# A change to a kernel

A Trainium2 kernel in raw Bass. Each change is traced through the code before it is run; then its result is given, and at the end why.

## The inputs

From the reference program:

~~~python
D_MODEL = 2048
BATCH = 1
SEQ = 256
DEPTH = 1
DEC_BATCH = 8
DEC_SEQ = 1
PAST_LEN = 2048
PAGE_SIZE = 128
N_HEADS = 8
HEAD_DIM = 64
V_DIM = 2 * HEAD_DIM
ATTN_QK_WIDTH = N_HEADS * 2 * HEAD_DIM
ATTN_V_WIDTH = N_HEADS * V_DIM
SSM_WIDTH = D_MODEL // 2
SSM_GROUP = 16
N_GROUPS = SSM_WIDTH // SSM_GROUP
STATE_DIM = 64
D_FF = 5504
CONV_W = 3
NUM_BUCKETS = 32
MAX_EXACT = NUM_BUCKETS // 2
MAX_DISTANCE = 128
Q_BLOCK = 128
LN_EPS = 1e-5
NEG_INF = -1e30
Q_END = ATTN_QK_WIDTH
K_END = 2 * ATTN_QK_WIDTH
V_END = K_END + ATTN_V_WIDTH
U_END = V_END + SSM_WIDTH
GA_END = U_END + D_MODEL
IN_WIDTH = GA_END + D_MODEL
kernel_name = 'diffattn_s5_gated_convffn_deepnorm_step'
~~~

The reference program's inputs, by name, type and shape:

~~~text
x_prompt: float32 [1, 256, 2048]
x_sample: float32 [8, 1, 2048]
cache_k: float32 [1, 160, 128, 8, 2, 64]
cache_v: float32 [1, 160, 128, 8, 128]
state_ssm_re: float32 [1, 8, 64, 64]
state_ssm_im: float32 [1, 8, 64, 64]
state_conv: float32 [1, 8, 2, 11008]
page_table: int32 [8, 16]
rel_bias: float32 [32, 8]
w_in: float32 [1, 2048, 8192]
lambda_q1: float32 [1, 64]
lambda_k1: float32 [1, 64]
lambda_q2: float32 [1, 64]
lambda_k2: float32 [1, 64]
subln_g: float32 [1, 128]
ssm_a_re: float32 [1, 64, 64]
ssm_a_im: float32 [1, 64, 64]
ssm_log_dt: float32 [1, 64]
ssm_b_re: float32 [1, 64, 64, 16]
ssm_b_im: float32 [1, 64, 64, 16]
ssm_c_re: float32 [1, 64, 16, 64]
ssm_c_im: float32 [1, 64, 16, 64]
ssm_d: float32 [1, 1024]
w_glu: float32 [1, 1024, 1024]
w_proj_attn: float32 [1, 1024, 2048]
w_proj_ssm: float32 [1, 1024, 2048]
w_out: float32 [1, 2048, 2048]
ln1_g: float32 [1, 2048]
ln1_b: float32 [1, 2048]
w_up: float32 [1, 2048, 11008]
conv_w: float32 [1, 3, 11008]
conv_b: float32 [1, 11008]
w_down: float32 [1, 5504, 2048]
ln2_g: float32 [1, 2048]
ln2_b: float32 [1, 2048]
~~~

## The kernel

This version passes the check below. Parts that the changes do not touch are left out, as marked.

~~~python
from contextlib import ExitStack
import numpy as np
import concourse.bass as bass
from concourse import mybir
ALU = mybir.AluOpType
ACT = mybir.ActivationFunctionType
AX = mybir.AxisListType
F32 = mybir.dt.float32
I32 = mybir.dt.int32
F32R = mybir.dt.float32r
P = 128
D = 2048
T = 256
B = 8
N = T + B
H = 8
HD = 64
PAGES = 16
POOL_PAGES = 160
KW = H * 2 * HD
SW = 1024
G = 64
S = 64
C = 16
# ... lines 25 to 27 left out
KT = D // P
HT = SW // P
NB = 32
SLOTS = 4
K_PLACES = 5
# ... lines 33 to 64 left out
def wait(eng, sem, value):
    if isinstance(value, int) and value <= 0:
        return
    eng.wait_ge(sem, value)
# ... lines 69 to 75 left out
    def wait(self, n=None):
        wait(self.eng, self.sem, self.base + (self.n if n is None else n))
    def enter(self, i, first, per):
        self.outer, self.per = self.base + self.n, per
# ... lines 80 to 84 left out
def in_pairs(kind, first, end):
    return [((kind, i), (kind, i + 1)) for i in range(first, end, 2)]
# ... lines 87 to 94 left out
GROUPS += in_pairs("g", 28, 30) + in_pairs("glu", 0, HT) + in_pairs("g", 30, 32)
SLOT_ORDER = [what for group in GROUPS for what in group]
SLOT = {what: n for n, what in enumerate(SLOT_ORDER)}
CHUNKS, CHUNK, FREED_BY = [], {}, []
for _group in GROUPS:
    _k_tiles = HT if _group[0][0] == "glu" else KT
    _n_chunks = _k_tiles * len(_group) // KT
    for _c in range(_n_chunks):
        CHUNK[_group[0], _c] = len(CHUNKS)
# ... lines 104 to 109 stand in the diff
    MAIL_ORDER += [("v_rows", _i), ("max_rows", _i), ("max", _i), ("sums", _i)] + ([("combine", _i - 1)] if _i else [])
    MAIL_ORDER += [("p_diff", _i)] + ([("k_rows", _i + 1)] if _i + 1 < H else [])
MAIL_ORDER += [("attention", H - 1), ("kv_sample", 0), ("combine", H - 1), ("prompt_states", 0), ("sample_states", 0)]
MAIL = {what: n for n, what in enumerate(MAIL_ORDER)}
# ... lines 114 to 119 left out
SPLIT_UP, SPLIT_DOWN = OUT - PROJ0, UP - PROJ0
def build(nc, a, out, scratch):
    with ExitStack() as ctx:
# ... lines 123 to 128 left out
        ring = sb("weight_ring", SLOTS * KT * P)
# ... lines 130 to 138 left out
        page_no = sb("page_numbers", B * PAGES, I32, rows=1)
        def overlay(*parts):
            with ExitStack() as stage:
                placed = [stage.enter_context(nc.sbuf_tensor(name, [P, cols], F32)) for name, cols in parts]
            return [t for t, (name, _) in zip(placed, parts) if not name.startswith("skip")]
        GATES = 2 * KT * N
        s_lo, m_hi, m_lo, a_hi, w_hi, a_lo, w_lo, s_hi = overlay(
            ("skip_x_gates", KT * N + GATES), ("ssm_lo", HT * N), ("skip1", 704), ("merged_hi", KT * N),
            ("merged_lo", KT * N), ("att_hi", HT * N), ("skip2", 888), ("weights_hi", 2 * KT * P), ("skip3", 32),
            ("att_lo", HT * N), ("skip4", HT * N), ("weights_lo", 2 * KT * P), ("ssm_hi", HT * N))
        h_hi, hid_hi, hid_lo, h_lo, late = overlay(
            ("h_hi", KT * N), ("hidden_hi", FT * N), ("hidden_lo", FT * N), ("skip5", 4136), ("h_lo", KT * N),
            ("skip_weights_lo", 2 * KT * P), ("ffn_scratch", 2144))
# ... lines 152 to 161 stand in the diff
            def cut(cols):
                at[0] += cols
                assert at[0] <= end, (at[0], end)
                return tensor[:, at[0] - cols:at[0]]
            return cut
        xt = work[:, 0:KT * N]
        gate = work[:, 4224:12672]
        k_all = work[:, 12672:14784]
        glu = work[:, 12672:14784]
        big = work[:, 15488:26840]
        v_pages = work[:, 15488:19584]
        q_b = [work[:, 19712 + 1024 * i:20736 + 1024 * i] for i in range(2)]
        BIAS = 23936
        bias = [work[:, BIAS + 256 * j:BIAS + 256 * (j + 1)] for j in range(2)]
        k_more = work[:, BIAS + 512:BIAS + 1536]
        mats = work[:, 26936:31032]
        att = work[:, 31064:33176]
        yg = work[:, 33176:35288]
        k_pages = work[:, 35288:39384]
        cut = cutter(work, 14784, 15488)
        o_rows, times, q_rows, xf = cut(256), cut(T), cut(P), cut(2 * PAIRS)
        cut = cutter(work, 21760, 23936)
        score = [cut(288) for _ in range(2)] + [work[:, 12384:12672]]
        s_sb, ax0, sums, w_new = cut(768), cut(512), cut(256), cut(64)
        qk_new, qk_smp = work[:, 19584:19648], work[:, 19648:19712]
        cut = cutter(work, 26048, 26936)
        v_t, v_rows, k_rows = [cut(T), work[:, BIAS + 1536:BIAS + 1792]], cut(T), cut(T)
        cut = cutter(work, 39384, 41496)
        tab = [cut(768) for _ in range(2)]
        p_diff_t = cut(384)
        cut = cutter(work, 41496, 42000)
# ... lines 193 to 202 stand in the diff
        xs_new, u_mask, y_mask = work[:, 19712:20224], work[:, 20224:20480], work[:, 20480:20736]
        xf_rows, xs_rows, kvs_rows = work[:, 20736:20992], work[:, 20992:21504], work[:, 21504:21760]
        gelu_t = work[:, 26936:29048]
        sq_prompt = work[:, 23936:25984]
        state_rows, par_rows, ln_rows = (work[:, 35288:37336], work[:, 37336:37848], work[:, 37848:38360])
        sq_sample, root_sample = times[:, 0:64], times[:, 64:128]
        mask4, signs, bias_nw = small[:, 320:324], small[:, 352:368], small[:, 432:496]
        bank = [ctx.enter_context(nc.psum_tensor(f"bank{i}", [P, 512], F32)) for i in range(8)]
        def chunk_weight(g, k, m):
            first = g % SLOTS * KT * P + (k * len(CHUNKS[g][0]) + m) * P
            return ring[:, first:first + P]
        def slot3(j, k0, k1):
            return ring[:, (j * KT + k0) * P:(j * KT + k1) * P].rearrange("p (k m) -> p k m", m=P)
        def rounded(t, k, width=N):
            return t[:, k * width:(k + 1) * width].bitcast(F32R)
        def weight(t, m, k):
# ... lines 219 to 236 stand in the diff
            return ring4[:, n % 4 * KW:(n % 4 + 1) * KW]
        def key_page(n):
            j = n % K_PLACES
            return k_more if j == 4 else k_pages[:, j * KW:(j + 1) * KW]
# ... lines 241 to 247 left out
        u3 = yg.rearrange("p (t n) -> p t n", t=HT)
        MT = mats.rearrange("p (t c) -> p t c", t=HT)
        fcut = cutter(late, 0, 2144)
        acc = [fcut(N) for _ in range(4)]
        th = [fcut(N) for _ in range(2)]
        up10 = fcut(2 * 10 * UP_PAIRS)
        up_rows = fcut(P)[0:2 * 10 * UP_PAIRS]
        lcut = cutter(work, 23936, 26048)
# ... lines 256 to 267 left out
        Y_CHUNKS = [(0, 0, 2), (0, 1, 3), (0, 2, 4), (1, 0, 1), (0, 3, 0), (1, 1, 7), (2, None, 6), (1, 2, 2), (1, 3, 3)]
# ... lines 269 to 272 left out
        ring_in = sems(*(f"weights_in{j}" for j in range(SLOTS)))
        k_in = sems(*(f"k_in{j}" for j in range(K_PLACES)))
# ... lines 275 to 282 left out
        rel_ready, const_ready, mt_zero, bpad_zero, times_ready = sems(
            "rel_ready", "constants_ready", "matrices_zeroed", "b_padding_zeroed", "times_ready")
        xs_tr, xs_copied, first_w_in = sems("x_sample_transposed", "x_sample_copied", "first_weights_in")
        xh_ready, xl_ready, zh_ready, zh_used, zl_ready = sems(
# ... lines 287 to 290 left out
        s5_tr, s5_used, s5_act, s5_dve = sems("s5_transposed", "s5_copied", "s5_act_steps", "s5_dve_steps")
        lam_exp, acc_zero = sems("lambda_exp", "pv_sums_zeroed")
        pool_c, dve_c, act_c = sems("pool_chain", "dve_chain", "act_chain")
        slot_done, z_read, zv_read = sems("m_tiles_done", "m_tiles_read_by_act", "m_tiles_read_by_dve")
# ... lines 295 to 332 left out
        def load_weights(eng, g):
            group, c = CHUNKS[g]
            w, col = weights_of(group[0])
            width, rows, j = P * len(group), KT * P // len(group), g % SLOTS
            eng.dma_start(ring[:, j * KT * P:(j + 1) * KT * P].rearrange("p (k m) -> p k m", m=width),
                          w[c * rows:(c + 1) * rows, col:col + width].rearrange("(k p) m -> p k m", p=P)
                          ).then_inc(ring_in[j], 16)
        @block.sync
        def _(sp):
            def load_slot(n, j, *parts, split=False):
                if split:
                    sp.wait_ge(wl_ready, n - SLOTS - PROJ0 + 1)
                else:
                    sp.wait_ge(slot_done, FREED_BY[len(CHUNKS) - SLOTS + j] + 1)
                k0 = 0
                for w, rows, col in parts:
                    src = w[0:rows, bass.ds(col, P)].rearrange("(k p) m -> p k m", p=P)
                    sp.dma_start(slot3(j, k0, k0 + rows // P), src).then_inc(ring_in[j], 16)
# ... lines 351 to 357 left out
            first = CHUNKS[0][0]
# ... lines 359 to 398 left out
            sp.dma_start(bass.AP(scratch.tensor, TOEP_AT, [[384, H], [1, 384]]), toep_rows[0:H, :]).then_inc(toep_out, 16)
# ... lines 400 to 407 left out
            def load_page(cache, n, place, arrived):
                at = sp.value_load(page_no[0:1, n:n + 1], min_val=0, max_val=POOL_PAGES - 1)
                sp.dma_start(place, cache[bass.ds(at, 1)].rearrange("o p k -> (o p) k")).then_inc(arrived, 16)
            def load_keys(b, p):
                n = PAGES * b + p
                wait(sp, k_free, 2 * (n - K_PLACES) + 2)
                load_page(ck, n, key_page(n), k_in[n % K_PLACES])
# ... lines 415 to 421 left out
            def store_rows(h, name, rows, stored):
                sp.wait_ge(mail_read, MAIL[name[0] + "_rows", h] + 1)
                sp.dma_start(out[name].rearrange("(c p) k -> p c k", p=P)[:, :, h * P:(h + 1) * P],
# ... lines 425 to 431 stand in the diff
            sp.dma_start(bass.AP(scratch.tensor, 0, [[P, H], [KW, B], [1, P]]), q_rows[0:64, :]).then_inc(q_out, 16)
            sp.wait_ge(q_out, 16)
            load_query(0)
# ... lines 435 to 444 stand in the diff
                             "N0", "N1", "V13", "N2", "N3", "N4"):
                    kind, p = what[0], int(what[1:]) if what[1:].isdigit() else 0
                    if kind == "K":
                        load_keys(i + 1, p)
                    elif kind == "N" and i + 2 < B:
                        load_keys(i + 2, p)
                    elif kind == "V" and (i or p > 3):
                        load_values(i, p)
                    elif kind == "P" and i:
                        load_values(i - 1, p)
                    elif kind == "Q" and i + 2 < B:
                        load_query(i + 2)
                    elif what == "Bias":
                        load_bias(i + 1)
                    elif what == "Sk":
                        store_rows(i, "k_prompt", k_rows, k_stored)
                    elif what == "Sv":
# ... lines 462 to 523 left out
            def load_down(i, o):
                k0, k1 = DOWN_PARTS[o % 3]
                j = (UP + o) % SLOTS
                sp.wait_ge(wl_ready, i * 12 + SPLIT_DOWN + o - SLOTS + 1)
                src = w_down[k0 * P:k1 * P, bass.ds(i * 4 * P + o // 3 * P, P)].rearrange("(k p) m -> p k m", p=P)
                sp.dma_start(slot3(j, 0, k1 - k0), src).then_inc(ring_in[j], 16)
# ... lines 530 to 538 left out
            for first, name in ((0, "ln2_g"), (32, "ln2_g"), (64, "ln2_b"), (96, "ln2_b")):
                for dst, c0 in ((late_par[first:first + 2, 0:1536], 0), (work[first:first + 2, 41216:41728], 1536)):
                    cols = dst.shape[1]
                    sp.dma_start(dst, a[name][:, c0:c0 + cols].to_broadcast([2, cols])).then_inc(rows_in2, 16)
# ... lines 543 to 559 left out
        def _(pool):
# ... lines 561 to 573 left out
            pool.memset(b_pad[:, :], 0.0).then_inc(bpad_zero, 1)
            pool.memset(MT[:, :, 256:512], 0.0).then_inc(mt_zero, 1)
            def fractions(n):
                turns, whole_turns, part = (tab[n % 2][:, k * 256:(k + 1) * 256] for k in range(3))
                pool.wait_ge(tv_ready, n + 1)
                ch.did(pool.tensor_scalar(whole_turns, turns, 1.5 * 2 ** 23, -1.5 * 2 ** 23, ALU.add, ALU.add))
                ch.wait()
                pool.tensor_tensor(part, turns, whole_turns, ALU.subtract).then_inc(tf_ready, 1)
            def products(b, p):
# ... lines 583 to 585 left out
                pool.wait_ge(k_in[n % K_PLACES], 16 * (n // K_PLACES + 1))
# ... lines 587 to 589 left out
            fractions(0)
            fractions(1)
            for p in range(PAGES):
                if p == 1:
# ... lines 594 to 602 stand in the diff
                        fractions(4 * i + 6)
                    if p == 5:
                        fractions(4 * i + 7)
                    if p == 11 and i + 2 < HT:
                        fractions(4 * i + 8)
                    if p == 14 and i + 2 < HT:
                        fractions(4 * i + 9)
# ... lines 610 to 614 left out
            def divide(k):
                if k == 0:
                    pool.wait_ge(first_centred, 1)
                elif k >= 4:
                    ch.wait(centred[k])
                pool.tensor_tensor(xtile(k), xtile(k), std_sb[0], ALU.mult).then_inc(norm_ready, 1)
            def h_low(k):
                pool.wait_ge(hn_ready, k + 1)
                cols = slice(k * N, (k + 1) * N)
                pool.tensor_tensor(h_lo[:, cols].bitcast(F32R), h_tmp[k % 4], h_hi[:, cols], ALU.subtract).then_inc(h_ready, 1)
# ... lines 625 to 640 left out
            pool.memset(work[:, 41216:41728], 0.0).then_inc(rows_zero, 1)
# ... lines 642 to 654 left out
        def _(pe):
# ... lines 656 to 663 left out
            def x_columns(j):
                pe.wait_ge(x_piece[j], 16)
                for k in range(4 * j, 4 * j + 4):
                    at = bank[(2, 3, 6, 7)[k % 4]]
# ... lines 668 to 690 left out
            def z_group(group, at={}):
                n, tiles = SLOT[group[0]], y_tiles if group[0][0] == "glu" else x_tiles
                per, step, done = KT // len(group), len(tiles) // 4, 0
                for c in range(len(tiles) // per):
                    g = CHUNK[group[0], c]
                    pe.wait_ge(ring_in[g % SLOTS], 16 * (g // SLOTS + 1))
                    for m in range(len(group)):
                        if c == 0:
                            wait(pe, z_read, n + m - 1)
                        for k in range(c * per, (c + 1) * per):
                            last = pe.matmul(bank[(n + m) % 2][:, 0:N], chunk_weight(g, k - c * per, m), tiles[k],
                                             start=(k == 0), stop=(k == len(tiles) - 1))
                            if k == len(tiles) - 1:
                                last.then_inc(slot_done, 1)
                            done += 1
                            if done % step == 0 and done // step in at:
                                at[done // step]()
            def z_groups(groups, at={}):
                first = 0
# ... lines 710 to 712 left out
            def z_tile(*group):
                z_group(group)
            def split_group(group, at={}):
                n, step = SLOT[group[0]], 0
                for c in range(2):
                    g = CHUNK[group[0], c]
                    pe.wait_ge(zh_ready, g - 1)
                    for m in range(2):
                        if c == 0:
                            wait(pe, z_read, n + m - 1)
                        for k in range(8):
                            w, dst = w_rounded(g)[:, k, m * P:(m + 1) * P].bitcast(F32R), bank[(n + m) % 2][:, 0:N]
                            pe.matmul(dst, w, x_rounded(8 * c + k), start=(c == 0 and k == 0), stop=False)
                            last = pe.matmul(dst, w, x_rest(8 * c + k), start=False, stop=False)
                        if m == 1:
                            last.then_inc(zh_used, 1)
                        step += 1
                        if step in at:
                            at[step]()
                    pe.wait_ge(zl_ready, g - 1)
                    for m in range(2):
                        for k in range(8):
                            last = pe.matmul(bank[(n + m) % 2][:, 0:N], w_rest(g)[:, k, m * P:(m + 1) * P].bitcast(F32R),
# ... lines 736 to 741 stand in the diff
            posted = [0]
            def post(what):
                assert MAIL[what] == posted[0], what
                wait(pe, mail_read, posted[0])
                posted[0] += 1
            def first_products(m, k0, k1):
                for k in range(k0, k1):
                    last = pe.matmul(bank[m][:, 0:N], chunk_weight(k // 8, k % 8, m), x_tiles[k], start=(k == 0), stop=(k == KT - 1))
                if k1 == KT:
                    last.then_inc(slot_done, 1)
# ... lines 752 to 763 left out
            pe.wait_ge(ring_in[0], 16)
# ... lines 765 to 768 left out
            pe.wait_ge(ring_in[1], 16)
# ... lines 770 to 787 left out
            def c_columns(k):
# ... lines 789 to 791 left out
                for t in range(2):
                    for r in range(2):
                        at = r * 1024 + (2 * k + t) * P
                        last = transpose(bank[4 + k][:, (2 * t + r) * P:(2 * t + r + 1) * P], c_rows[:, at:at + P])
                last.then_inc(s5_tr, 1)
            def scan_rows():
                pe.wait_ge(s5_dve, 3)
                pe.wait_ge(s5_used, 1)
# ... lines 800 to 805 left out
            def first_states():
                pe.wait_ge(s5_used, 2)
# ... lines 808 to 811 left out
            def b_columns(k):
                pe.wait_ge(s5_dve, 4)
                pe.wait_ge(s5_used, 3 + k)
                for t in range(2):
                    for r in range(2):
                        at = r * 1024 + (2 * k + t) * P
# ... lines 818 to 820 left out
            def bu(t, p):
                n = 4 * t + p
                if p == 0:
                    pe.wait_ge(s5_used, 10)
                    pe.wait_ge(z_read, SLOT["u", t] + 1)
# ... lines 826 to 831 left out
            def cx(t, p):
# ... lines 833 to 836 left out
                for r in range(2):
                    at = (2 + r) * P + 32 * p
# ... lines 839 to 841 left out
            def scores(h, blk, j):
# ... lines 843 to 845 left out
                elif blk:
                    pe.wait_ge(z_read, SLOT["k", h] + 1)
# ... lines 848 to 859 left out
            def values_to_rows(h):
                post(("v_rows", h))
                pe.wait_ge(z_read, SLOT["v", h] + 1)
# ... lines 863 to 898 left out
                        {2: first_states, 5: lambda: b_columns(0), 6: lambda: b_columns(1), 7: lambda: b_columns(2),
                         8: lambda: b_columns(3)})
            def query_rows():
# ... lines 902 to 908 stand in the diff
            bu(0, 2)
# ... lines 910 to 917 stand in the diff
                for j in range(2):
# ... lines 919 to 925 stand in the diff
                    pe.wait_ge(um_ready, 1)
                    pe.wait_ge(sc_read, 2 * (H - 1))
                for t in range(t0, t0 + 2):
# ... lines 929 to 942 left out
            def outputs_and_inputs(t, first):
                cx(t, first)
# ... lines 945 to 955 left out
            for i in range(H - 1):
                t, whole = i + 1, i + 2 < HT
# ... lines 958 to 962 left out
                at = {2: lambda: (values_to_rows(i), pages_pv(i - 1, 12, 13)),
# ... lines 964 to 1007 left out
            pe.wait_ge(xs_ready, 4 * HT)
# ... lines 1009 to 1045 left out
            def products(m, off, sums, width=N, between=None):
# ... lines 1047 to 1061 left out
                last.then_inc(slot_done, 1)
# ... lines 1063 to 1065 left out
            pe.wait_ge(z_read, PROJ0 - 1)
# ... lines 1067 to 1069 left out
            def proj(i):
                for j in range(4):
                    if j == 1:
                        pe.wait_ge(z_read, PROJ0)
# ... lines 1074 to 1170 left out
        def _(act):
            ch = Chain(act, act_c)
            def copy(dst, src, scale=1.0):
                return act.activation(dst, src, ACT.Copy, scale=scale)
            def row(k):
                return s5_rows[0:PAIRS, k * P:(k + 1) * P]
            for k in range(1, KT, 2):
                act.wait_ge(tr, k + 1)
                copy(xtile(k)[:, 0:T], bank[(2, 3, 6, 7)[k % 4]][:, 0:T]).then_inc(x_act, 1)
            def round_weights(g):
                act.wait_ge(ring_in[g % SLOTS], 16 * (g // SLOTS + 1))
# ... lines 1182 to 1187 stand in the diff
            act.wait_ge(xs_copied, 1)
            act.wait_ge(x_dve, KT // 2)
            act.wait_ge(x_act, KT // 2)
            for k in range(KT):
                copy(x_rounded(k), xtile(k)).then_inc(xh_ready, 1)
            round_weights(2)
            def evict(what):
                kind, i = what
                n = SLOT[what]
                src = bank[n % 2][:, 0:N]
                act.wait_ge(slot_done, n + 1)
                if kind == "q":
                    copy(head_of(att, i), src).then_inc(z_read, 1)
                elif kind == "k":
                    copy(head_of(k_all, i), src).then_inc(z_read, 1)
                elif kind == "u":
                    copy(head_of(yg, i), src).then_inc(z_read, 1)
                elif kind == "v":
                    wait(act, mail, MAIL["v_rows", i - 2] + 1 if i > 1 else 0)
                    copy(v_smp[:, 8 * i:8 * i + 8], src[:, T:N])
                    copy(v_t[i % 2], src[:, 0:T]).then_inc(z_read, 1)
                elif kind == "g":
                    act.activation(gate[:, i * N:(i + 1) * N], src, ACT.Tanh, scale=0.5).then_inc(z_read, 1)
                else:
                    act.activation(glu[:, i * N:(i + 1) * N], src, ACT.Tanh, scale=0.25).then_inc(z_read, 1)
                if n in FREES and FREES[n] + SLOTS < len(CHUNKS):
                    load_weights(act, FREES[n] + SLOTS)
# ... lines 1215 to 1219 left out
                act.wait_ge(mail, taken[0] + 1)
                taken[0] += 1
            def setup_copy(n, dst, src):
# ... lines 1223 to 1229 stand in the diff
                               ).then_inc(tv_ready, 1)
            def rotation(n):
                cos, neg_sin, sin = (tab[n % 2][:, k * 256:(k + 1) * 256] for k in range(3))
                act.wait_ge(tf_ready, n + 1)
                ch.did(act.activation(cos, sin, ACT.Abs))
                ch.did(act.activation(neg_sin, sin, ACT.Sin, scale=-TWO_PI_DOWN))
                ch.wait()
                act.activation(cos, cos, ACT.Sin, scale=-TWO_PI_DOWN, bias=small[:, 4:5])
                act.activation(sin, sin, ACT.Sin, scale=TWO_PI_DOWN).then_inc(tab_ready, 1)
            def final_states(n):
                act.wait_ge(xs_ready, n + 1)
                copy(xf.rearrange("p (r q) -> p r q", r=2)[:, :, n],
                     x_st[n % 2].rearrange("p (r n) -> p r n", r=2)[:, :, T - 1]).then_inc(xf_read, 1)
            def exps(h, blk):
                act.wait_ge(sc_read, 2 * h + (1 if blk else 2))
                first, width = (0, T) if blk else (512, P)
                for j in range(2):
                    k = 2 * (1 - blk) + j
                    cols = s_sb[:, first + j * width:first + (j + 1) * width]
# ... lines 1249 to 1254 left out
            def key_rows(h):
                take(("k_rows", h))
                wait(act, k_stored, 16 * h)
                copy(k_rows, bank[2][:, 0:T]).then_inc(mail_read, 1)
            def value_rows(h):
                take(("v_rows", h))
                wait(act, v_stored, 16 * h)
                copy(v_rows, bank[2][:, 0:T]).then_inc(mail_read, 1)
            def p_diff_copy(h):
                take(("p_diff", h))
                copy(p_diff_t, bank[2][:, 0:384]).then_inc(mail_read, 1)
            def attention(h):
                take(("attention", h))
                copy(head_of(att, h, T), bank[2][:, 0:T]).then_inc(mail_read, 1)
            def sums_copy(b):
                take(("sums", b))
                copy(sums[:, 32 * b:32 * b + 32], bank[2][:, 0:32]).then_inc(mail_read, 1)
# ... lines 1272 to 1275 left out
            def copy_sums(b):
                act.wait_ge(v_used, PAGES * (b + 1))
                wait(act, mail, MAIL["combine", b - 1] + 1 if b else 0)
                copy(o_rows, bank[5][:, 0:2 * P]).then_inc(o_copied, 1)
# ... lines 1280 to 1287 left out
            setup_copy(0, toep_rows[0:H, :], bank[4][0:H, 0:384])
            act.wait_ge(tr, KT + 2)
            for first, end in ((0, PAGES - 1), (PAGES - 1, PAGES)):
                far = bank[5][:, (first > 0) * H:(first > 0) * H + H]
                last = copy(bias_pg[:, first * 16:end * 16].rearrange("p (g h j) -> p g h j", h=H, j=2),
                            far.unsqueeze(1).unsqueeze(3).to_broadcast([P, end - first, H, 2]))
# ... lines 1294 to 1296 left out
            evict(("q", 2))
            evict(("q", 3))
            round_weights(5)
            round_weights(6)
            evict(("q", 4))
            evict(("q", 5))
            round_weights(7)
# ... lines 1304 to 1309 stand in the diff
            copy(qk_smp.rearrange("p (h b) -> p h b", h=H), att3[:, :, T:N]).then_inc(smp_ready, 1)
            turns(0)
            turns(1)
            take(("q_rows", 0))
            copy(q_rows[0:64, :], bank[2][0:64, 0:P], HD ** -0.5).then_inc(mail_read, 1)
            rotation(0)
            evict(("u", 0))
            rotation(1)
            final_states(0)
            turns(2)
            evict(("k", 0))
            final_states(1)
            turns(3)
            rotation(2)
            evict(("k", 1))
            rotation(3)
            final_states(2)
            turns(4)
            evict(("k", 2))
# ... lines 1329 to 1343 stand in the diff
                            bank[2 + 2 * j][:, 0:64].rearrange("p (h b) -> p h b", h=H), HD ** -0.5)
            last.then_inc(mail_read, 1)
            evict(("v", 0))
            key_rows(0)
            for i in range(H - 1):
                t, whole = i + 1, i + 2 < HT
                tiles = [what for group in ROUNDS[i] for what in group]
# ... lines 1351 to 1355 left out
                rotation(4 * t + 2)
                if not whole:
                    evict(tiles[0])
                turns(4 * t + 3)
                final_states(4 * t + 1)
                if whole:
                    evict(tiles[0])
# ... lines 1363 to 1393 left out
            act.wait_ge(y_ready, HT)
            act.wait_ge(ys_ready, 1)
            act.wait_ge(cs_done, HT // 2)
# ... lines 1397 to 1429 left out
            copy(conv_state[:, 30 * FT:32 * FT], bank[3][:, 8 * FT + 4 * KT:10 * FT + 4 * KT]).then_inc(late_read, 1)
            take(("kv_sample", 0))
            copy(kvs_rows[0:64, :], bank[2][0:64, 0:T]).then_inc(mail_read, 1)
            combined(B - 1)
            take(("prompt_states", 0))
            copy(xf_rows[0:PAIRS, :], bank[2][0:PAIRS, 0:2 * P]).then_inc(mail_read, 1)
            take(("sample_states", 0))
            copy(xs_rows, bank[2][:, :]).then_inc(mail_read, 1)
            def high(g, off, branch=False, k_tiles=KT):
                g, j = g + off // SLOTS, off % SLOTS
                base = 16 * (len(CHUNKS) // SLOTS)
                act.wait_ge(ring_in[j], (g + 1) * 32 + base if branch else (g + 1) * 16 + base + 16 * 4)
# ... lines 1442 to 1461 left out
            def deviation(ln):
# ... lines 1463 to 1465 left out
                if ln:
                    scaled_y(KT - 1)
                    copy(stats[0:64].bitcast(F32R), bank[7][0:64, 0:N], -1.0).then_inc(stats_hi, 1)
                else:
                    copy(mean_y[ln], bank[7][:, 0:N], -1.0).then_inc(mean_copied, 1)
# ... lines 1471 to 1498 left out
            def up_rows_copy(i, pairs):
                act.wait_ge(upt_done, i + 1)
                wait(act, upr_stored, 64 * i)
                copy(up_rows[0:20 * pairs], bank[4][0:20 * pairs, 0:P]).then_inc(upt_read, 1)
            first_tails = up10.rearrange("p (v r q) -> p v r q", v=2, q=UP_PAIRS)
            for t in range(2 * UP_PAIRS):
# ... lines 1505 to 1508 left out
                act.wait_ge(slot_done, OUT + t + 1)
                copy(w_cols[v], bank[t % 4][:, N:NW]).then_inc(wc_ready, 1)
# ... lines 1511 to 1517 left out
                copy(first_tails[:, v, :, q], bank[t % 4][:, T - 2:N]).then_inc(tap0, 1)
# ... lines 1519 to 1523 left out
            def up(i, pairs):
                tails = up10[:, 0:20 * pairs].rearrange("p (v r q) -> p v r q", v=2, q=pairs)
                for q in range(pairs):
                    wait(act, hid_ready, UP_PAIRS * i + q - 1)
                    for v in range(2):
# ... lines 1529 to 1531 left out
                        act.wait_ge(slot_done, OUT + 12 * i + t + 1)
# ... lines 1533 to 1535 left out
                        copy(tails[:, v, :, q], bank[t % 4][:, T - 2:N]).then_inc(tap0, 1)
# ... lines 1537 to 1544 left out
            first = SPLIT_DOWN // 4
# ... lines 1546 to 1574 left out
            copy(stats[64:P].bitcast(F32R), std_sb[1][64:P]).then_inc(stats_hi, 1)
            act.wait_ge(rstd_ready, 2)
            for n in range(0, len(Y_CHUNKS), 2):
                c, _, b = Y_CHUNKS[n]
# ... lines 1579 to 1583 left out
        def _(dve):
# ... lines 1585 to 1598 left out
                if k == 2:
                    dve.wait_ge(xs_tr, 1)
                    dve.tensor_copy(x3[:, :, T:N], bank[4][:, 0:P].rearrange("p (k b) -> p k b", b=B)).then_inc(xs_copied, 1)
            def rest_of_weights(g):
# ... lines 1603 to 1608 stand in the diff
                dve.tensor_tensor(x_rest(k), xtile(k), x_rounded(k).bitcast(F32), ALU.subtract).then_inc(xl_ready, 1)
            rest_of_weights(2)
            dve.wait_ge(rows_in, 48)
            dve.wait_ge(s5_act, 1)
# ... lines 1613 to 1619 left out
            link(dve.tensor_copy(whole[0:PAIRS], t_im))
            link(dve.tensor_copy(tmp, whole[0:PAIRS]))
            link(dve.tensor_tensor(turns, t_im, tmp, ALU.subtract))
# ... lines 1623 to 1646 left out
            for k in range(4):
                dve.wait_ge(s5_tr, 1 + k)
                src = bank[4 + k][:, :].rearrange("p (t r q g c) -> p t r q g c", t=2, r=2, q=4, g=2)
                dst = MT[:, 2 * k:2 * k + 2, 256:512].rearrange("p t (r q g c) -> p t r q g c", r=2, q=4, g=2)
# ... lines 1651 to 1656 left out
                last.then_inc(s5_used, 1)
# ... lines 1658 to 1660 left out
            dve.tensor_copy(scan_par[:, :], bank[4][:, 0:7 * PAIRS]).then_inc(s5_used, 1)
            rest_of_weights(6)
            dve.wait_ge(s5_used, 5)
# ... lines 1664 to 1667 left out
            for r, ((x, y), op) in enumerate((((fr, fi), ALU.subtract), ((fi, fr), ALU.add))):
                ch.did(dve.tensor_tensor(w0, b_re, x, ALU.mult))
                link(dve.tensor_tensor(w1, b_im, y, ALU.mult))
                for g in range(2):
                    rows = slice(64 * g, 64 * g + 64)
                    dst = b_pad[rows, r * 1024:(r + 1) * 1024].rearrange("p (q c) -> p q c", c=2 * C)[:, :, g * C:(g + 1) * C]
                    last = dve.tensor_tensor(dst, w0[rows], w1[rows], op)
# ... lines 1675 to 1681 left out
            dve.tensor_copy(x0[:, :], bank[5][:, :]).then_inc(s5_used, 1)
            dve.wait_ge(lam_in, 6 * 16)
            lam = small[:, 64:64 + 4 * HD].rearrange("p (m k d) -> p m k d", m=2, k=2)
            prod = lam_prod.rearrange("p (m d) -> p m d", m=2)
            link(dve.tensor_tensor(prod, lam[:, :, 0, :], lam[:, :, 1, :], ALU.mult))
            dve.tensor_reduce(small[:, 26:28], prod, AX.X, ALU.add).then_inc(s5_dve, 2)
            for k in range(4):
# ... lines 1689 to 1694 stand in the diff
            dve.wait_ge(lam_exp, 1)
            link(dve.tensor_tensor(small[:, 25:26], small[:, 29:30], small[:, 28:29], ALU.subtract))
            link(dve.tensor_scalar(small[:, 25:26], small[:, 25:26], -LAM_INIT, None, ALU.add))
            ch.did(dve.tensor_scalar(small[:, 30:31], small[:, 24:25], 1.0 - LAM_INIT, None, ALU.mult))
# ... lines 1699 to 1703 left out
            x0r, x0i = (x0[:, r * 256:(r + 1) * 256].rearrange("p (b q) -> p b q", b=B) for r in range(2))
            xar, xai = (ax0[:, r * 256:(r + 1) * 256].rearrange("p (b q) -> p b q", b=B) for r in range(2))
            xtr, xti = (ax_tmp[:, r * 256:(r + 1) * 256].rearrange("p (b q) -> p b q", b=B) for r in range(2))
# ... lines 1707 to 1739 left out
            def maxima(h, blk):
# ... lines 1741 to 1744 left out
                first, width = (0, T) if blk else (512, P)
# ... lines 1746 to 1792 left out
            def shift(b):
                dve.wait_ge(mail, MAIL["max", b] + 1)
                s3 = score[b % 3][:, 0:272].rearrange("p (g c) -> p g c", c=16)
                dve.tensor_tensor(s3, s3, bank[2][:, 0:16].unsqueeze(1).to_broadcast([P, PAGES + 1, 16]),
                                  ALU.subtract).then_inc(mail_read, 1)
# ... lines 1798 to 1808 left out
            def reduce_pages(b, *pages):
                if b < B:
                    for p in pages:
                        reduce_page(b, p)
            states(0, 0)
            states(0, 1)
            reduce_pages(0, 0, 1)
            states(0, 2, lambda: reduce_page(0, 2))
            reduce_pages(0, 3, 4)
# ... lines 1818 to 1827 stand in the diff
            for i in range(H - 1):
                t, b = i + 1, i + 1
                page_max(i)
# ... lines 1831 to 1836 left out
                if i == H - 2:
                    u_new = u3[:, :, T:N].unsqueeze(2).to_broadcast([P, HT, 4, B])
                    mask = mask4.unsqueeze(1).unsqueeze(3).to_broadcast([P, HT, 4, B])
                    dve.wait_ge(z_read, SLOT["u", HT - 1] + 1)
                    dve.tensor_tensor(u_mask.rearrange("p (t q b) -> p t q b", t=HT, q=4), u_new, mask, ALU.mult
# ... lines 1842 to 1853 left out
                if i == H - 2:
                    dve.wait_ge(bs_done, HT // 2)
# ... lines 1856 to 1860 left out
                if i == H - 2:
                    reduce_pages(b, 12, 13)
                    dve.wait_ge(cs_done, HT // 2)
# ... lines 1864 to 1898 left out
            dve.wait_ge(z_read, SLOT["v", H - 1] + 1)
# ... lines 1900 to 1913 left out
            dve.wait_ge(z_read, SLOT["glu", HT - 1] + 1)
# ... lines 1915 to 1917 left out
            dve.tensor_tensor(s_lo[:, :].bitcast(F32R), glu, s_hi[:, :], ALU.subtract).then_inc(ssm_ready, 1)
# ... lines 1919 to 1924 left out
            def low(m, off, k_tiles=KT):
                dve.wait_ge(wh_ready, m + 1)
                dve.wait_ge(slot_done, PROJ0 + m - 1)
                cols = slice((off % 2) * KT * P, (off % 2) * KT * P + k_tiles * P)
                dve.tensor_tensor(w_lo[:, cols].bitcast(F32R), slot3(off % SLOTS, 0, k_tiles).rearrange("p k m -> p (k m)"),
                                  w_hi[:, cols], ALU.subtract).then_inc(wl_ready, 1)
            def merge(i):
                for j in range(4):
# ... lines 1933 to 1936 left out
                    dve.wait_ge(slot_done, PROJ0 + n + 1)
# ... lines 1938 to 1947 left out
                    dve.tensor_tensor(m_lo[:, bass.ds(n * N, N)].bitcast(F32R), one, m_hi[:, bass.ds(n * N, N)],
                                      ALU.subtract).then_inc(merged_ready, 1)
# ... lines 1950 to 1959 left out
            def low_sum(n):
                dve.wait_ge(gh_ready, n + 1)
                dve.scalar_tensor_tensor(gy_lo[:, n * NW:n * NW + N].bitcast(F32R), xtile(n), ln_par[:, n:n + 1],
                                         gy_hi[:, n * NW:n * NW + N], ALU.mult, ALU.subtract).then_inc(gy_ready, 1)
            def add_tile(ln, n, count):
# ... lines 1965 to 1982 left out
                dve.wait_ge(slot_done, count)
                dve.tensor_tensor(tile, tile, bank[n % 2][:, 0:N], ALU.add).then_inc(zv_read, 1)
                dve.wait_ge(zv_read, LN_BASE[ln] + n + 1)
                if n == 1:
                    dve.wait_ge(first_mean, ln + 1)
                    for k in range(2):
                        dve.tensor_tensor(xtile(k), xtile(k), c, ALU.subtract).then_inc(shifted, 1)
# ... lines 1990 to 1995 left out
            def deviation(ln):
                dve.wait_ge(var_done, ln + 1)
                dve.wait_ge(msq_ready, ln + 1)
                dve.tensor_tensor(std_sb[ln], bank[5][:, 0:N], mean_sq[ln], ALU.subtract).then_inc(var_ready, 1)
                if not ln:
                    dve.wait_ge(mean_copied, 1)
                    first = x3[:, 0:4, :]
# ... lines 2003 to 2013 left out
            dve.tensor_tensor(gy_cols[1].bitcast(F32R), ln1, gy_cols[0], ALU.subtract).then_inc(gy_ready, 1)
# ... lines 2015 to 2083 left out
            dve.tensor_tensor(stats[96:P].bitcast(F32R), std_sb[1][96:P], stats[96:P], ALU.subtract).then_inc(stats_ready, 1)
# ... lines 2085 to 2089 left out
            for n in range(1, len(Y_CHUNKS), 2):
                c, _, b = Y_CHUNKS[n]
# ... lines 2092 to 2118 left out
    for name, shape, _ in _OUTS:
# ... lines 2120 to 2124 left out
~~~

## The check

Each version is built for the chip and then run in the instruction-level simulator with its race detector on. The run must end, and the outputs must be finite and agree with the reference within bounds. A version can fail by a data race, a semaphore race, a deadlock, NaN or inf, wrong values, a read of memory that it has not written, or a refusal by the build. The simulator fills memory that was never written with NaN and refuses most reads of bytes that still belong to an earlier tile.

## Change 1, to the kernel above

~~~diff
--- before.py
+++ after.py
@@ -104,6 +104,9 @@
         FREED_BY.append(SLOT[_group[_c - _n_chunks]])
         CHUNKS.append((_group, _c))
 FREES = {n: g for g, n in enumerate(FREED_BY)}
+LATE_GROUPS = [(("u", 0),), (("k", 6), ("k", 7)), (("u", 1),), (("v", 0),)]
+EARLY = CHUNK[("u", 0), 0] - CHUNK[("q", 2), 0]
+LATE = [g for g, (group, _) in enumerate(CHUNKS) if group in LATE_GROUPS]
 MAIL_ORDER = [("q_rows", 0), ("new_scores", 0), ("k_rows", 0)]
 for _i in range(H):
     MAIL_ORDER += [("attention", _i - 1)] if _i else []
@@ -152,10 +155,9 @@
         NW = N + 2
         gy_hi, gy_lo = overlay(("skip_x_and_hidden", KT * N + 6 * N), ("scaled_sums_hi", KT * NW), ("scaled_sums_lo", KT * NW))
         norm_rows, norm_stats = overlay(("skip_to_h_lo", 31064), ("norm_rows", D), ("skip6", 13 * N - D), ("norm_stats", 2 * N))
-        xq_hi_0, wq_hi, wq_lo_0, xq_lo_0, wq_lo_1, xq_lo_1, xq_hi_1 = overlay(
-            ("skip_to_k", 12672), ("xq_hi_0", HT * N), ("skip7", 704), ("wq_hi", 2 * KT * P), ("wq_lo_0", KT * P), ("skip8", 128),
-            ("xq_lo_0", HT * N), ("skip9", 3064), ("wq_lo_1", 2 * KT * P), ("skip10", 5920), ("xq_lo_1", HT * N),
-            ("skip11", 320), ("xq_hi_1", HT * N))
+        xq_hi, xq_lo, wq_hi, wq_lo_0, wq_lo_1 = overlay(
+            ("skip_x", KT * N), ("xq_hi", KT * N), ("xq_lo", KT * N), ("skip7", 2816), ("wq_hi", 2 * KT * P),
+            ("wq_lo_0", KT * P), ("skip8", 5304), ("wq_lo_1", 2 * KT * P))
         work = sb("work", 42000)
         def cutter(tensor, start, end):
             at = [start]
@@ -193,10 +195,10 @@
         bias_pg, new_sc, v_smp = cut(256), cut(P), cut(64)
         cut = cutter(late_par, 0, 1784)
         rot, x_st, scan_par = cut(512), [cut(512) for _ in range(2)], cut(7 * PAIRS)
-        cut = cutter(work, 4224, 12672)
-        c_rows, b_work, b_pad, x0_rows, toep_rows, x0, lam_prod, whole, ax_tmp = (
-            cut(2 * HT * P), cut(2048), cut(2048), cut(512), cut(384), cut(512), cut(P), cut(P), cut(512))
-        whole = whole.bitcast(I32)
+        c_rows, b_work, b_pad = work[:, 36952:39000], work[:, 12672:14720], work[:, 39384:41432]
+        cut = cutter(work, 22048, 23936)
+        x0, ax_tmp, _, x0_rows, lam_prod, whole = cut(512), cut(512), cut(32), cut(512), cut(P), cut(P)
+        toep_rows, whole = k_more[:, 0:384], whole.bitcast(I32)
         s5_rows = yg
         x_rows = work[:, 15488:15488 + 3 * D].rearrange("p (c d) -> p c d", c=3)
         table = k_pages[0:NB + 1, 0:OH_COLS]
@@ -219,18 +221,24 @@
             return rounded(t, (m % 2) * KT + k, P)
         def xtile(k):
             return xt[:, k * N:(k + 1) * N]
-        def x_half(halves, k):
-            return halves[k // HT][:, k % HT * N:(k % HT + 1) * N].bitcast(F32R)
         def x_rounded(k):
-            return x_half((xq_hi_0, xq_hi_1), k)
+            return xq_hi[:, k * N:(k + 1) * N].bitcast(F32R)
         def x_rest(k):
-            return x_half((xq_lo_0, xq_lo_1), k)
+            return xq_lo[:, k * N:(k + 1) * N].bitcast(F32R)
         def w_rounded(g):
             return wq_hi[:, g % 2 * KT * P:(g % 2 + 1) * KT * P].rearrange("p (k m) -> p k m", m=2 * P)
         def w_rest(g):
             if g % 2 == 0:
                 return wq_lo_1[:, :].rearrange("p (k m) -> p k m", m=4 * P)[:, :, 0:2 * P]
             return wq_lo_0[:, :].rearrange("p (k m) -> p k m", m=2 * P)
+        def half_chunk(tensor, first, part):
+            return tensor[:, first + part * KT * P // 2:first + (part + 1) * KT * P // 2]
+        def late_hi(part):
+            return half_chunk(wq_hi, 0, part)
+        def late_lo(part):
+            return half_chunk(wq_hi, KT * P, part)
+        def ring_half(e, part):
+            return half_chunk(ring, LATE[e] % SLOTS * KT * P, part)
         def ring_chunk(g):
             return ring[:, g % SLOTS * KT * P:(g % SLOTS + 1) * KT * P].rearrange("p (k m) -> p k m", m=2 * P)
         def page(ring4, n):
@@ -425,7 +433,7 @@
                              rows.rearrange("p (c d) -> p c d", c=2)).then_inc(stored, 16)
             sp.wait_ge(page_in, 16)
             sp.wait_ge(tr_used, 3)
-            sp.wait_ge(slot_done, H)
+            sp.wait_ge(s5_used, 4)
             for p in range(K_PLACES):
                 load_keys(0, p)
             sp.wait_ge(mail_read, MAIL["q_rows", 0] + 1)
@@ -435,10 +443,11 @@
             load_query(1)
             for p in range(K_PLACES, PAGES):
                 load_keys(0, p)
+            for p in range(K_PLACES):
+                load_keys(1, p)
+            sp.wait_ge(slot_done, SLOT["v", 0] + 1)
             for p in range(4):
                 load_values(0, p)
-            for p in range(K_PLACES):
-                load_keys(1, p)
             for i in range(H - 1):
                 for what in ("Sk", "P14", "P15", "V0", "K5", "V1", "K6", "Sv", "V2", "K7", "V3", "Bias", "K8", "Q", "V4", "K9",
                              "V5", "K10", "V6", "K11", "V7", "V8", "K12", "V9", "K13", "V10", "K14", "V11", "K15", "V12",
@@ -594,9 +603,11 @@
                     fractions(2)
                 if p == 3:
                     fractions(3)
+                if p == 9:
+                    fractions(4)
+                if p == 11:
+                    fractions(5)
                 products(0, p)
-            fractions(4)
-            fractions(5)
             for i in range(H):
                 for p in range(PAGES if i + 1 < B else 0):
                     if p == 3:
@@ -736,6 +747,41 @@
                                              x_rounded(8 * c + k), start=False, stop=(c == 1 and k == 7))
                         if c == 1:
                             last.then_inc(slot_done, 1)
+                        step += 1
+                        if step in at:
+                            at[step]()
+            def late_group(group, at={}):
+                n, step = SLOT[group[0]], 0
+                per = KT // len(group)
+                for c in range(len(group)):
+                    e = LATE.index(CHUNK[group[0], c])
+                    final = c == len(group) - 1
+                    for part in range(2):
+                        pe.wait_ge(zh_ready, EARLY + 2 * e + part + 1)
+                        w = late_hi(part).rearrange("p (k m) -> p k m", k=per // 2)
+                        for m in range(len(group)):
+                            dst = bank[(n + m) % 2][:, 0:N]
+                            if c == 0 and part == 0:
+                                wait(pe, z_read, n + m - 1)
+                            for k in range(per // 2):
+                                x = c * per + part * per // 2 + k
+                                rounded_w = w[:, k, m * P:(m + 1) * P].bitcast(F32R)
+                                pe.matmul(dst, rounded_w, x_rounded(x), start=x == 0, stop=False)
+                                last = pe.matmul(dst, rounded_w, x_rest(x), start=False, stop=False)
+                        last.then_inc(zh_used, 1)
+                        step += 1
+                        if step in at:
+                            at[step]()
+                    for part in range(2):
+                        pe.wait_ge(zl_ready, EARLY + 2 * e + part + 1)
+                        w = late_lo(part).rearrange("p (k m) -> p k m", k=per // 2)
+                        for m in range(len(group)):
+                            for k in range(per // 2):
+                                x = c * per + part * per // 2 + k
+                                last = pe.matmul(bank[(n + m) % 2][:, 0:N], w[:, k, m * P:(m + 1) * P].bitcast(F32R),
+                                                 x_rounded(x), start=False, stop=x == KT - 1)
+                            if final and part:
+                                last.then_inc(slot_done, 1)
                         step += 1
                         if step in at:
                             at[step]()
@@ -902,7 +948,7 @@
                 post(("q_rows", 0))
                 pe.wait_ge(smp_ready, 1)
                 transpose(bank[2][0:64, 0:P], qk_smp).then_inc(mail, 1)
-            z_group((("u", 0),), {1: query_rows})
+            late_group((("u", 0),), {1: query_rows})
             z_group((("k", 0), ("k", 1)), {1: lambda: (bu(0, 0), bu(0, 1))})
             cx(0, 0)
             cx(0, 1)
@@ -910,8 +956,8 @@
             bu(0, 3)
             z_tile(("k", 2), ("k", 3))
             z_group((("k", 4), ("k", 5)), {4: lambda: (cx(0, 2), cx(0, 3))})
-            z_tile(("k", 6), ("k", 7))
-            z_tile(("u", 1))
+            late_group((("k", 6), ("k", 7)))
+            late_group((("u", 1),))
             def new_scores():
                 post(("new_scores", 0))
                 pe.wait_ge(qk_ready, 1)
@@ -919,7 +965,7 @@
                     rows = slice(64 * j, 64 * j + 64)
                     last = pe.matmul(bank[2 + 2 * j][:, 0:64], ones[rows, :], qk_new[rows, :], start=True, stop=True)
                 last.then_inc(mail, 1)
-            z_group((("v", 0),), {2: new_scores})
+            late_group((("v", 0),), {2: new_scores})
             keys_to_rows(0)
             def sample_bu(t0):
                 if t0 == 0:
@@ -1182,6 +1228,12 @@
                 wait(act, zh_used, g - 3)
                 wait(act, zl_ready, g - 3)
                 copy(w_rounded(g).bitcast(F32R), ring_chunk(g)).then_inc(zh_ready, 1)
+            def round_late(e):
+                act.wait_ge(ring_in[LATE[e] % SLOTS], 16 * (LATE[e] // SLOTS + 1))
+                for part in range(2):
+                    act.wait_ge(zh_used, EARLY + 2 * e + part - 1)
+                    act.wait_ge(zl_ready, EARLY + 2 * e + part - 1)
+                    copy(late_hi(part).bitcast(F32R), ring_half(e, part)).then_inc(zh_ready, 1)
             act.wait_ge(rows_in, 48)
             act.wait_ge(const_ready, 7)
             act.activation(small[0:PAIRS, 2:4], small[0:PAIRS, 0:2], ACT.Exp).then_inc(s5_act, 1)
@@ -1223,7 +1275,7 @@
                 act.wait_ge(tr, KT + n + 1)
                 copy(dst, src).then_inc(tr_used, 1)
             def turns(n):
-                act.wait_ge(s5_used, 5)
+                act.wait_ge(s5_used, 10)
                 act.wait_ge(times_ready, 1)
                 wait(act, xs_ready, n - 1)
                 act.activation(tab[n % 2][:, 0:256], times, ACT.Identity, scale=scan_par[:, PAIRS + n:PAIRS + n + 1]
@@ -1304,6 +1356,7 @@
             act.wait_ge(lam_in, 6 * 16)
             act.wait_ge(s5_dve, 6)
             act.activation(small[:, 28:30], small[:, 26:28], ACT.Exp).then_inc(lam_exp, 1)
+            round_late(0)
             evict(("q", 6))
             evict(("q", 7))
             act.wait_ge(z_read, SLOT["q", H - 1] + 1)
@@ -1329,15 +1382,19 @@
             evict(("k", 3))
             final_states(3)
             turns(5)
+            round_late(1)
             evict(("k", 4))
             evict(("k", 5))
+            round_late(2)
             evict(("k", 6))
-            rotation(4)
             evict(("k", 7))
+            round_late(3)
             act.wait_ge(z_read, SLOT["k", H - 1] + 1)
             copy(qk_smp.rearrange("p (h b) -> p h b", h=H), k_all3[:, :, T:N]).then_inc(smp_ready, 1)
+            rotation(4)
+            round_late(4)
+            evict(("u", 1))
             rotation(5)
-            evict(("u", 1))
             take(("new_scores", 0))
             for j in range(2):
                 last = copy(new_sc.rearrange("p (b h j) -> p j h b", h=H, j=2)[:, j],
@@ -1603,6 +1660,17 @@
                 dve.wait_ge(zh_ready, g - 1)
                 wait(dve, zh_used, g - 2 if g > 3 else 0)
                 dve.tensor_tensor(w_rest(g).bitcast(F32R), ring_chunk(g), w_rounded(g), ALU.subtract).then_inc(zl_ready, 1)
+            def rest_of_late(e):
+                for part in range(2):
+                    dve.wait_ge(zh_ready, EARLY + 2 * e + part + 1)
+                    if e == 0:
+                        dve.wait_ge(zh_used, 6)
+                    elif e == 2:
+                        dve.wait_ge(zh_used, EARLY + 2 * e + 1)
+                    else:
+                        dve.wait_ge(slot_done, {1: SLOT["u", 0], 3: SLOT["k", H - 1], 4: SLOT["u", 1]}[e] + 1)
+                    dve.tensor_tensor(late_lo(part).bitcast(F32R), ring_half(e, part), late_hi(part), ALU.subtract
+                                      ).then_inc(zl_ready, 1)
             dve.wait_ge(times_ready, 1)
             for k in range(KT):
                 dve.wait_ge(xh_ready, k + 1)
@@ -1689,6 +1757,7 @@
                 dve.wait_ge(s5_tr, 7 + k)
                 dve.tensor_copy(MT[:, 2 * k:2 * k + 2, 0:256],
                                 bank[4 + (6 + k) % 4][:, :].rearrange("p (t c) -> p t c", t=2)).then_inc(s5_used, 1)
+            rest_of_late(0)
             dve.wait_ge(s5_used, 10)
             dve.wait_ge(s5_tr, 10)
             dve.memset(bank[5][:, 0:2 * P], 0.0).then_inc(acc_zero, 1)
@@ -1818,10 +1887,17 @@
             states(0, 3, lambda: reduce_page(0, 5))
             reduce_pages(0, 6, 7, 8, 9)
             y_out(0)
-            reduce_pages(0, 10, 11, 12, 13, 14, 15)
+            rest_of_late(1)
+            reduce_pages(0, 10)
+            rest_of_late(2)
+            reduce_pages(0, 11)
+            rest_of_late(3)
             dve.wait_ge(z_read, SLOT["k", H - 1] + 1)
             dve.tensor_tensor(qk_new.rearrange("p (h b) -> p h b", h=H), att3[:, :, T:N], k_all3[:, :, T:N],
                               ALU.mult).then_inc(qk_ready, 1)
+            reduce_pages(0, 12)
+            rest_of_late(4)
+            reduce_pages(0, 13, 14, 15)
             dve.wait_ge(mail_read, MAIL["new_scores", 0] + 1)
             sc2 = new_sc.rearrange("p (x j) -> p x j", j=2)
             link(dve.tensor_tensor(sc2, sc2, bias_nw.unsqueeze(2).to_broadcast([P, B * H, 2]), ALU.add))
~~~

### Trace

**1. Inventory, in diff order.**
- `LATE_GROUPS`, `EARLY`, `LATE`: chunk indices.
- Overlay: `xq_hi`, `xq_lo` become whole; `wq_*` get new skips.
- S5 set-up buffers move: `c_rows`, `b_work`, `b_pad`, `x0`, `ax_tmp`, `x0_rows`, `lam_prod`, `whole`, `toep_rows`.
- New views `late_hi`, `late_lo`, `ring_half`.
- SP: key loads wait on `s5_used` 4 instead of `slot_done` H; keys of sample 1 go before values; values wait on `slot_done`.
- Pool: `fractions(4)`, `fractions(5)` move to p 9 and 11.
- PE: `late_group` for u0, k6/k7, u1, v0.
- ACT: `round_late`; `turns` waits 10; rotations 4 and 5 move.
- DVE: `rest_of_late`, page reductions interleaved.

**2. Indices.** The printed rounding calls, the `g - 1` waits and the PE order give chunks q0/q1 = 0,1; q2..q7 = 2..7; u0 = 8; k0..k7 = 9..16; u1 = 17; v0 = 18. So `EARLY` = 6, `LATE` = [8,15,16,17,18]. SLOT: u0 = 8, k7 = 16, u1 = 17, v0 = 18. The table `{1: u0, 3: k7, 4: u1}` fits these.

**3. Overlay addresses.** KT*N = 4224. `xq_hi` 4224..8448, `xq_lo` 8448..12672, +2816 gives `wq_hi` 15488..19584, `wq_lo_0` 19584..21632, +5304 gives `wq_lo_1` 26936..31032. The weight buffers stay where they were. `xq_*` now lie in `gate`. Does a gate eviction overwrite x before v0 has read it? Gate tiles are evicted in the rounds or after them, after `slot_done` of a later PE matmul; the PE finishes matmuls in program order, so v0's reads are over. `score[2]` (12384..12672) is first used for b = 2, in round 1, after DVE's `mail` waits that follow v0.

**4. Moved set-up buffers.**
- `b_work` 12672..14720 lies under `k_all`. `evict(("k", 0))` follows `turns(0)`, which waits `s5_used` 10; b_pad products precede that. Ordered.
- `b_pad` 39384..41432 lies under `tab` and `p_diff_t`. The first `tab` write is `turns(0)`. Old value 5 would let it run before `b_columns`; 10 comes after the last copy of `b_columns(3)`. The changed wait covers exactly this.
- `x0` 22048..22560 and `ax_tmp` 22560..23072 lie under `score[1]` and `s_sb`. Those are written from round 0 onward, after the x0 arithmetic earlier in DVE's queue, whose last steps go through `link` and so are waited for. `score[0]` ends at 22048, so the early `reduce_pages(0, ...)` misses `x0`.
- `x0_rows` 23104..23616 equals `ax0`. `ax0` is written after the copy from bank 5 into `x0`, itself after the PE transpose. `x0`, `ax_tmp`, `ax0` do not overlap one another.
- `lam_prod` and `whole` end at 23872, under `sums`, first written later; bias starts at 23936.

**5. Key pages over `c_rows` and `toep_rows`.** `c_rows` 36952..39000 lies under places 1 to 3. The loop `for k in range(4)` increments `s5_used` to 1..4 after each `s5_tr`, so 4 means all C transposes were read. Removing `slot_done` H: its old duty was `xq_lo_1` in that range, now gone. Did it also guard `q_b[0]` (19712..) against `wq_lo_0`? `load_query(0)` follows `mail_read` of q_rows, which follows all q evictions. Place 4 (24448..) overlies `toep_rows`, read by the DMA counted in `toep_out`; the wait for it would be in lines 400 to 407, left out. The bias loads that read that scratch need it too. `table` reaches `c_rows` only if `OH_COLS` exceeds 1664; its value is left out.

**6. Late views.** Half = 1024 columns. Single: per 16, k = 8 by 128. Pair: per 8, k = 4 by 256. Both match the ring's row-major k. x index for pair c=1, part=1, k=3: 8+4+3 = 15, stop. Start only at x = 0, once per bank. `slot_done` is incremented on the last part per m: m=0, then m=1.

**7. ACT against PE and DVE on `late_hi`.** e=0 part 0: waits 5 and 5; chunk 6 used gives `zh_used` 5, and its half 0..2048 is free. Part 1 waits 6. e=1: waits 7, 8, exactly u0's parts. e=4: 13, 14. Every prior reader is counted in one of the two semaphores.

**8. `late_lo` (columns 2048..4096 of `wq_hi`).** e=0: chunk 7's rounded weights; `zh_used` 6 closes PE. DVE's own read is `rest_of_weights(7)`, not printed, but PE's chunk 7 needs its `zl_ready` before `b_columns(3)`, which DVE awaited. e=1: `slot_done` 9. e=2: `zh_used` 11, the first hi part of e=2, issued and finished after e=1's low matmuls. e=3: `slot_done` 17. e=4: 18.

**9. Ring reload.** Chunk 15 loads at evict k2, 16 at k3, 17 at k4, 18 at k5, each ahead of its `round_late` on ACT; chunk 8 at q4. A late ring slot is refilled only after an eviction whose `slot_done` followed PE's wait for all `zl_ready`, so both readers are done.

**10. Deadlock, e=0.** ACT halts in `round_late(0)` for `zh_used` 6, before evict q6. PE chunk 7 has `b_columns(0)` at step 5, waiting `s5_dve` 4; ACT already passed `s5_dve` 6. PE's bank waits need `z_read` 6, given by evict q5. `zl_ready` 6 needs `round_weights(7)`, already issued. Then u0 needs `z_read` 7 (evict q6, next) and `smp_ready`. No cycle.

**11. Deadlock, e=1..4.** Pool at p=9 awaits `tv_ready` 5: `turns(4)`, needing `xs_ready` 3, before DVE's page 9. At p=11 it awaits `turns(5)`, ahead of `round_late(1)`. `rest_of_late(2)` awaits `zh_used` 11: PE needs `zl_ready` 10 (done) and `round_late(2)`, which waits 9 and 10. `round_late(4)` awaits `zl_ready` 14 from `rest_of_late(3)`, after pages 10 and 11, independent of it. `rotation(4)` before it needs `tf_ready` 5, served at p=9. v0's step 2 needs `qk_ready`, placed before `rest_of_late(4)`. PE v0 needs `z_read` 17, evict k7. Clear.

**12. SP order.** `load_keys(1, 4)`: n = 20, `k_free` 32, page 15 of sample 0. DVE reaches page 15 after `rest_of_late(4)`, which needs u1 and ACT but no values. Then `slot_done` 19 guards `v_pages` 15488..19584, exactly `wq_hi`. PE's v0 awaits nothing from SP at that point.

**13. Weighing.** No printed line yields a fault. Riskiest new access: key page 4 over `toep_rows`, whose guard is not printed; next, `b_pad` under `tab`, closed by `act.wait_ge(s5_used, 10)`, and value pages over `wq_hi`, closed by `sp.wait_ge(slot_done, SLOT["v", 0] + 1)`. The forecast is a pass.

Verdict before the run: it passes the check (chance of passing: 82 in 100).

### Result

The version passed the check. It also gave the right result on a Trainium2 chip.

## Why change 1 passed

A near version failed with a data race:

~~~text
RaceCondition: Single-core race (core 0)
WRITE(work) without proper synchronization with prior op READ(work) which is PE instruction #416, but this WRITE is only synchronized with PE instructions through #415.
Prior Instruction I-5571 :  PE Matmult wait:S[s5_copied]>=6 out=[dt.float32@bank5_set:[[512, 128], [1, 128]]] in=[dt.float32@ident_set:[[128, 128], [1, 128]], dt.float32@work_set+40152:[[42000, 128], [1, 128]]] start_tensor_calc=True stop_tensor_calc=True is_transpose=True tile_size=(128, 128) tile_position=(0, 0) 
[cut]
~~~

From that version to this one:

~~~diff
--- before.py
+++ after.py
@@ -1276,5 +1276,5 @@
                 copy(dst, src).then_inc(tr_used, 1)
             def turns(n):
-                act.wait_ge(s5_used, 5)
+                act.wait_ge(s5_used, 10)
                 act.wait_ge(times_ready, 1)
                 wait(act, xs_ready, n - 1)
~~~

The easiest place to break is the rotation table laid over `b_pad`. `b_pad` is `work[:, 39384:41432]`. `tab` is cut from 39384 in pieces of 768, so `tab[1]` starts at 40152.

`s5_used` reaches 4 with the C copies, 5 with `scan_par`, 6 with `x0`, and 7 to 10 with the copies that follow `b_columns(0)` to `b_columns(3)`. With `act.wait_ge(s5_used, 5)`, ScalarE could run `turns` while the PE was still transposing `b_pad`.

The near version's message shows this. The unprotected read is a transpose of `work_set+40152` into bank 5, waiting for `s5_copied` 6. Since 40152 - 39384 = 768 = 6 * 128 with r = 0, it belongs to `b_columns(3)`, whose wait is `3 + k` = 6. The message does not print the write; likely it is `turns(1)` into `tab[1][:, 0:256]`.

With `act.wait_ge(s5_used, 10)`, the last copy has already waited for `s5_tr` 10, which follows every B transpose. The deciding rule, stated by the message, is that a write must be synchronised with every prior read of the same bytes by another engine; program order on ScalarE says nothing about the PE. The reported chip run was right as well.

The trace in hindsight. The forecast was right. Step 4 decided it: it placed `b_pad` under `tab` and said "Old value 5 would let it run before `b_columns`"; the near version's race confirms that for `b_columns(3)`. For `b_columns(0)` to `b_columns(2)` the sentence is too broad: `evict(("q", 7))` on ScalarE had already waited for `slot_done` 8, which the PE raises after them and before `b_columns(3)` at step 8, and the message says that the write was synchronised through #415. Step 13 ranked `toep_rows` under key page 4 above this place, although the guard on it is not printed. The pass leaves no race there in this build, but the line is still unseen. Steps 5 (that guard and `OH_COLS`), 8 (`rest_of_weights(7)`) and 12 (who increments `k_free`) rested on left-out lines. The pass also settles the open questions of deadlock in steps 10 to 12.

To carry over. When a set-up buffer is moved under a buffer that another engine writes, recount the semaphore value at the last read of the old data and check that the first writer waits for that value, not for an earlier step of the same semaphore.
